# A change to a kernel

A Trainium2 kernel in raw Bass. Each change is traced through the code before it is run; then its result is given, and at the end why.

## The inputs

From the reference program:

~~~python
D_MODEL = 1024
BATCH = 1
SEQ = 512
DEPTH = 4
CHUNK = 64
N_MIXERS = 3
EPS = 1e-6
N_FOX = (DEPTH + 2) // 3
N_S5 = (DEPTH + 1) // 3
N_POOL = DEPTH // 3
FOX_HEADS = 16
FOX_HEAD_DIM = D_MODEL // FOX_HEADS
Q_BLOCK = 128
FOX_IN = 3 * D_MODEL + FOX_HEADS
FORGET_BIAS_CENTER = 3.0
S5_GROUP = 16
S5_GROUPS = D_MODEL // S5_GROUP
S5_STATE = 64
S5_DT_MIN = 1e-3
S5_DT_MAX = 1e-1
POOL_WINDOWS = (2, 4, 8, 16)
POOL_GROUPS = len(POOL_WINDOWS)
POOL_WIDTH = D_MODEL // POOL_GROUPS
D_FF = -(-8 * D_MODEL // (3 * 256)) * 256
F32 = jnp.float32
DEPTH_2 = 2
MLA_HEADS = 8
QK_NOPE_DIM = 64
QK_ROPE_DIM = 32
V_HEAD_DIM = 64
Q_LORA_RANK = 256
KV_LORA_RANK = 128
QK_HEAD_DIM = QK_NOPE_DIM + QK_ROPE_DIM
D_ATTN = MLA_HEADS * V_HEAD_DIM
ROPE_THETA = 10000.0
SSD_HEADS = 8
SSD_HEAD_DIM = 64
SSD_GROUPS = 2
SSD_STATE = 128
CONV_WIDTH = 4
CHUNK_2 = 128
D_SSD = SSD_HEADS * SSD_HEAD_DIM
D_CONV = D_SSD + 2 * SSD_GROUPS * SSD_STATE
D_MIX = D_ATTN + D_SSD
N_MOD = 6
def setup_inputs(seed=0):
    out = dict(first_inputs(seed))
    for name, value in second_inputs(seed + 1).items():
        if name != "x":
            out[name + "_2"] = value
    return out
def setup_inputs(seed=0):
    import zlib
    import numpy as np
    out = dict(_drawn_inputs(seed))
    spreads = {}
    factors = {'s5_a_re': 8.0,
     'pool_b': 8.0,
     'norm2_w_2': 2.722,
     'b_ada_2': 3.353,
     'q_a_norm_w_2': 8.0,
     'kv_a_norm_w_2': 8.0,
     'q_nope_norm_w_2': 8.0,
     'q_pe_norm_w_2': 8.0,
     'k_nope_norm_w_2': 8.0,
     'k_pe_norm_w_2': 8.0,
     'conv_b_2': 8.0,
     'd_skip_2': 3.04,
     'ssd_norm_w_2': 3.938}
    for name, (base, spread) in spreads.items():
        noise = np.random.default_rng([zlib.crc32(name.encode()), seed]).standard_normal(out[name].shape)
        drawn = base * np.exp(spread * noise) if base else spread * noise
        out[name] = __import__('jax').numpy.asarray(drawn.astype(out[name].dtype))
    for name, factor in factors.items():
        out[name] = (out[name] * factor).astype(out[name].dtype)
    return out
~~~

## The kernel

This version passes the check below. Parts that the changes do not touch are left out, as marked.

~~~python
from contextlib import ExitStack, contextmanager
import numpy as np
import concourse.bass as bass
from concourse import mybir
F32 = mybir.dt.float32
F32R = mybir.dt.float32r
BF16 = mybir.dt.bfloat16
I32 = mybir.dt.int32
ALU = mybir.AluOpType
ACT = mybir.ActivationFunctionType
AX = mybir.AxisListType
P = 128
S = 512
ST = S // P
D = 1024
DK = D // P
FF = 2816
FK = FF // P
EPS = 1e-6
FH = 16
G5, N5, C5 = 64, 64, 16
WINDOWS = (2, 4, 8, 16)
MH = 8
NOPE, ROPE = 64, 32
QH = NOPE + ROPE
# ... lines 26 to 30 left out
BIG = -1e30
SLOT = DK * 512
FH_K = FK // 2
# ... lines 34 to 39 left out
        self.sem = sem
        self.done = 0
    def at(self, n):
        return n + self.done
SEMAPHORES = """
    diag_ready rms_spread ada_in ada_summed ada_done
    w_hi_ready prod_done hi_ready
    h_ready turned sp_y sp_u sp_e sp_ln c_ready v_taken exp_ready pt_ready o_taken max_ready p_turned pv_done
    cm_ready q_staged k_staged ck_done logits_ready logits_taken quad_taken diff_ready pooled pads_clear
    biased s5_rows s5_step s5_loaded s5_act bin_ready cin_ready bt_ready bu_taken x_ready ct_ready5 y_taken
    b_turned c_turned bu_ready y_ready angles second_loaded sines conv_ready acs_ready
    cb_ready acsT_ready xdtd_ready bt_ready2 st_ready am_ready decay_ready xdt_ready l_ready sc_ready
# ... lines 52 to 58 stand in the diff
    return not isinstance(n, int) or n > 0
class Chain:
    def __init__(self, sem):
        self.sem, self.base, self.k = sem, 0, 0
    def __call__(self, eng, ins):
        self.k += 1
        ins.then_inc(self.sem, 1)
        eng.wait_ge(self.sem, self.base + self.k)
    @contextmanager
    def loop(self, eng, n, per):
# ... lines 69 to 75 left out
    at, n = {}, 0
    for name, rows in (("mix", 32), ("ffn", 32), ("final", 8), ("s5_d", 8), ("pool_b", 8), ("pool_s", 8)):
        at[name] = n
# ... lines 79 to 81 left out
        at[name] = n
        n += rows
    for name, rows in (("q_a", 4), ("kv_a", 2), ("conv_b", 16), ("ssd_n", 8), ("conv_w", 64), ("c", 8)):
        at[name] = n
# ... lines 86 to 88 left out
def shape_constants():
    ident = np.eye(P)
    rot = np.zeros((P, P))
    for i in range(ROPE // 2):
        rot[NOPE + ROPE // 2 + i, NOPE + i] = -1
        rot[NOPE + i, NOPE + ROPE // 2 + i] = 1
    last = np.zeros((P, P))
    last[P - 1] = 1
    future = np.where(np.arange(P)[None, :] > np.arange(P)[:, None], BIG, 0)
    half = (np.arange(P)[:, None] // N5 == (np.arange(P)[None, :] % 32) // C5).astype(float)
    rc = np.stack([1 / np.minimum(np.arange(16) + 1, w) for w in WINDOWS]).reshape(1, 64) * np.ones((P, 1))
    inv = (1.0 / (np.float32(10000.0) ** (np.arange(0, ROPE, 2, dtype=np.float32) / np.float32(ROPE)))).astype(np.float32)
    invc = np.zeros((P, 1))
    invc[NOPE:QH, 0] = np.tile(inv, 2)
# ... lines 103 to 109 stand in the diff
        n += v.shape[1]
    return at, np.concatenate(list(parts.values()), axis=1).astype(np.float32)
CONST_AT, CONSTS = shape_constants()
SPREAD = np.zeros((32, 2 * MH, QH), np.float32)
for _n in range(2 * MH):
    SPREAD[2 * _n, _n, :NOPE] = 1
    SPREAD[2 * _n + 1, _n, NOPE:] = 1
SPREAD = SPREAD.reshape(32, -1)
class Machine:
    def __init__(self, nc, ctx, d):
        self.nc, self.d, self.ctx = nc, d, ctx
        def sb(name, shape, dt=F32):
            return ctx.enter_context(nc.sbuf_tensor(name, shape, dt))
        base = nc.sbuf_base
        base = ((base() if callable(base) else base) + 31) // 32 * 32
        sb("arena", [P, (2 * DK + FK) * S + 4 * HALF_SLOT])
        def at(name, floats, shape, dt=F32):
            return nc.alloc_sbuf_tensor_at(name, shape, dt, offset=base + 4 * floats)
        self.h = at("hT", 0, [P, DK, S])
        self.act = at("act", DK * S, [P, FK, S])
        self.misc = at("misc", (DK + FK) * S, [P, 18 * S])
        self.h_hi = at("h_hi", 0, [P, DK, S], F32R)
        self.h_lo = at("h_lo", DK * S, [P, DK, S], F32R)
        self.a_hi = at("a_hi", 2 * DK * S, [P, FH_K, S], F32R)
        self.a_lo = at("a_lo", (2 * DK + FH_K) * S, [P, FH_K, S], F32R)
# ... lines 135 to 141 stand in the diff
        self.std = sb("std", [P, S])
        self.rstd = sb("rstd", [P, S])
        self.consts = sb("consts", [P, CONSTS.shape[1]])
        self.cols = sb("cols", [P, 384])
        self.mean_w = sb("mean_w", [P, P])
        self.ones = sb("ones", [P, P])
        self.identb = sb("identb", [P, P], BF16)
        self.futureb = sb("futureb", [P, P], BF16)
        self.pastb = sb("pastb", [P, P], BF16)
        self.eps = sb("eps", [P, 1])
# ... lines 152 to 161 left out
        self.gather = self.c("gather")
        self.spread = sb("spread", [32, 16 * QH])
        self.rowmask = sb("rowmask", [P, 4])
        self.ones16 = sb("ones16", [FH, S])
        self.small = sb("small", [P, 512])
        self.wf = sb("wf", [P, 2, DK, FH])
        self.mod = sb("mod", [P, 2, 48])
        self.tok_v = self.act[:, 0:8, :].rearrange("p a s -> p (a s)").rearrange("p (t d) -> p t d", t=ST)
        self.tok_out = self.act[:, 8:16, :].rearrange("p a s -> p (a s)").rearrange("p (t d) -> p t d", t=ST)
        self.ps = ctx.enter_context(nc.psum_tensor("ps", [P, 8, S], F32))
        self.w_in = [ctx.enter_context(nc.semaphore(f"w_in{i}")) for i in range(2)]
        self.chunk_done = ctx.enter_context(nc.semaphore("chunk_done"))
        self.counts = {name: Count(ctx.enter_context(nc.semaphore(name))) for name in SEMAPHORES}
        self.sem = {name: c.sem for name, c in self.counts.items()}
        self.dve = Chain(ctx.enter_context(nc.semaphore("dve_chain")))
        self.acts = Chain(ctx.enter_context(nc.semaphore("act_chain")))
        self.pool = Chain(ctx.enter_context(nc.semaphore("pool_chain")))
    def c(self, name):
        a, b = CONST_AT[name]
        return self.consts[:, a:b]
# ... lines 182 to 185 left out
    def at(self, name, n):
        return n + self.counts[name].done
    def loads(self, todo):
        def run(sp):
# ... lines 190 to 199 left out
    def load_one(self, sp, load, c0, j, slot, wait):
        aps = load(j, self.w[slot])
        if wait:
            sp.wait_ge(self.chunk_done, j + (c0 - 1))
        for dst, src in aps:
            sp.dma_start(dst, src).then_inc(self.w_in[slot], 32 // len(aps))
def finish(m, **totals):
    for name, n in totals.items():
        m.count(name).done += n
class Stage:
# ... lines 210 to 215 left out
    def vector(self, e): pass
    def scalar(self, e): pass
    def gpsimd(self, e): pass
    def end(self): pass
    def landed(self, pe, j, parity):
        if isinstance(j, int):
            pe.wait_ge(self.m.w_in[parity], 32 * ((self.c0 + j) // 2 + 1))
        else:
            i, u = j
            pe.wait_ge(self.m.w_in[parity], i * 32 + 32 * ((self.c0 + u) // 2 + 1))
# ... lines 226 to 241 left out
def val(j):
    return j if isinstance(j, int) else j[0] * 2 + j[1]
def par(j):
    return (j if isinstance(j, int) else j[1]) % 2
# ... lines 246 to 251 left out
            e.wait_ge(m.sem["sq_ready"], m.at("sq_ready", k + 1))
# ... lines 253 to 255 left out
            last.then_inc(m.sem["sq_used"], 1)
# ... lines 257 to 264 left out
                e.wait_ge(m.sem["sq_used"], m.at("sq_used", k - 1))
            nc.scalar.activation(m.sq[:, k % 2, :], m.x[:, k, :], ACT.Square).then_inc(m.sem["sq_ready"], 1)
        e.wait_ge(m.sem["sq_used"], m.at("sq_used", DK))
        nc.scalar.activation(m.rms[:], m.ps[:, 7, 0:ST], ACT.Sqrt, bias=m.eps[:, 0:1]).then_inc(m.sem["std_ready"], 1)
    def vector(self, e):
        m, nc = self.m, self.m.nc
        e.wait_ge(m.sem["std_ready"], m.at("std_ready", 1))
        m.dve(e, nc.vector.reciprocal(m.rms[:], m.rms[:]))
        for t in range(ST):
            nc.vector.tensor_scalar(m.diag[:, t, :], m.c("ident"), m.rms[:, t:t + 1], None, ALU.mult).then_inc(m.sem["diag_ready"], 1)
        e.wait_ge(m.sem["rms_spread"], m.at("rms_spread", 1))
    def end(self):
        finish(self.m, sq_ready=DK, sq_used=DK, std_ready=1, diag_ready=ST, rms_spread=1)
# ... lines 278 to 285 left out
                e.wait_ge(m.sem["h_scaled"], m.at("h_scaled", k + 1))
# ... lines 287 to 289 left out
    def vector(self, e):
        m, nc = self.m, self.m.nc
        self.stats.vector(e)
        out = m.sem["h_scaled" if self.shift else "h_ready"]
        for k in range(DK):
            nc.vector.scalar_tensor_tensor(self.dst(k), m.x[:, k, :], self.gain(k), m.ps[:, 6, :], ALU.mult, ALU.mult).then_inc(out, 1)
    def dst(self, k):
        return self.m.h[:, k, :]
    def end(self):
        self.stats.end()
        finish(self.m, h_ready=DK)
        if self.shift:
            finish(self.m, h_scaled=DK)
class GateUp(Stage):
# ... lines 304 to 308 left out
        self.src = w.rearrange("(k p) n -> p k n", p=P)
# ... lines 310 to 312 left out
    def tensor(self, e):
        m, nc = self.m, self.m.nc
        h_ready, taken = m.count("h_ready"), m.count("pair_taken")
# ... lines 316 to 330 left out
    def scalar(self, e):
        m, nc = self.m, self.m.nc
        taken, half = m.count("pair_taken"), m.count("half_ready")
# ... lines 334 to 342 left out
    def vector(self, e):
        m, nc = self.m, self.m.nc
        taken, half = m.count("pair_taken"), m.count("half_ready")
# ... lines 346 to 357 left out
    def end(self):
        if self.norm:
            self.norm.end()
        finish(self.m, pair_taken=self.n, half_ready=self.n)
class Project(Stage):
    def __init__(self, m, w, src, gate=None, turn=None, tok=None):
        super().__init__(m)
        self.tok = tok if tok is not None else m.tok_out
        self.srcs, self.gate, self.turn = src, gate, turn
# ... lines 367 to 372 left out
    def tensor(self, e):
        m, nc = self.m, self.m.nc
        taken = m.count("out_taken")
        if self.turn:
            for k in range(self.turn):
# ... lines 378 to 380 left out
                    last = nc.tensor.transpose(m.ps[:, 4 + k % 4, t * P:(t + 1) * P], self.tok[:, t, k * P:(k + 1) * P], m.c("ident"))
                last.then_inc(m.sem["turned"], 1)
        def chunk(j):
            slot = (self.c0 + par(j)) % 2
            self.landed(e, j, slot)
            if not (isinstance(j, int) and j < 2):
                e.wait_ge(taken.sem, val(j) + (taken.done - 1))
# ... lines 388 to 393 left out
            last.then_inc(m.chunk_done, 1)
        pairs(e, self.n, 2, chunk)
    def vector(self, e):
        m, nc = self.m, self.m.nc
        taken = m.count("out_taken")
        for k in range(self.turn or 0):
            e.wait_ge(m.sem["turned"], m.at("turned", k + 1))
            nc.vector.tensor_copy(m.h[:, k, :], m.ps[:, 4 + k % 4, :]).then_inc(m.sem["h_ready"], 1)
        def chunk(j):
            e.wait_ge(m.chunk_done, val(j) + (self.c0 + 1))
# ... lines 404 to 407 left out
            last.then_inc(taken.sem, 1)
        for j in range(self.n):
            chunk(j)
    def end(self):
        finish(self.m, out_taken=self.n, h_ready=self.turn or 0, turned=self.turn or 0)
class Softplus:
    def __init__(self, m, y, a, b, out):
        self.m, self.y, self.a, self.b, self.out = m, y, a, b, out
    def scalar(self, e):
# ... lines 417 to 419 left out
        nc.scalar.activation(self.a, self.a, ACT.Exp, scale=-1.0).then_inc(m.sem["sp_e"], 1)
# ... lines 421 to 434 left out
    def end(self):
        finish(self.m, sp_y=1, sp_e=1, sp_u=1, sp_ln=1)
class FoxV(Stage):
# ... lines 438 to 446 left out
    def tensor(self, e):
        m, nc = self.m, self.m.nc
        self.norm.tensor(e)
        for j in range(2):
            slot = (self.c0 + j) % 2
# ... lines 452 to 454 left out
                e.wait_ge(m.sem["sp_y"], m.at("sp_y", 1))
            for k in range(DK):
                if j == 0:
                    e.wait_ge(m.sem["h_ready"], m.at("h_ready", k + 1))
                for t in range(ST):
                    last = nc.tensor.matmul(m.ps[:, 4 * j + t, :], m.h[:, k, t * P:(t + 1) * P], v[:, k, :], start=k == 0, stop=k == DK - 1)
# ... lines 461 to 471 stand in the diff
        for j in range(2):
            e.wait_ge(m.chunk_done, self.c0 + j + 1)
# ... lines 474 to 479 stand in the diff
        e.wait_ge(m.chunk_done, self.c0 + 1)
        nc.vector.tensor_scalar(self.sp.y, m.ps[0:FH, 4, :], m.small[0:FH, self.l:self.l + 1], -1.0, ALU.add, ALU.mult).then_inc(m.sem["sp_y"], 1)
# ... lines 482 to 493 stand in the diff
        if j >= lag:
            return p, j - lag
        return (p - 1 if isinstance(p, int) else (p[0], p[1] - 1)), j - lag + self.per
    def s(self, p, j):
        return val(p) * self.per + j
    def setup_views(self):
        m = self.m
        v = m.misc
        self.lg = [v[:, i * S:(i + 1) * S] for i in (8, 9)]
        self.pb = [v[:, i * S:(i + 1) * S] for i in (10, 11)]
        self.pt = [v[:, i * S:(i + 1) * S] for i in (12, 13)]
        self.nm = m.small[:, 100:104]
        self.rs = m.small[:, 104:108]
        self.ri = m.small[:, 108:110]
    def logits(self, e, p, j):
        m, nc, s, t = self.m, self.m.nc, self.s(p, j), j % ST
        if due(s - 1):
            e.wait_ge(m.sem[self.taken], m.at(self.taken, s - 1))
        q, k = self.q(p, j), self.k(p, j)
        nc.tensor.matmul(m.ps[:, 4 + j % 2, 0:(t + 1) * P], q[:, t * P:(t + 1) * P], k[:, 0:(t + 1) * P], start=True, stop=False)
        nc.tensor.matmul(m.ps[:, 4 + j % 2, t * P:(t + 1) * P], m.identb[:], m.futureb[:], start=False, stop=True).then_inc(m.sem["logits_ready"], 1)
    def turn(self, e, p, j):
        m, nc, s, t = self.m, self.m.nc, self.s(p, j), j % ST
        e.wait_ge(m.sem["exp_ready"], m.at("exp_ready", s + 1))
        if due(s):
            e.wait_ge(m.sem["pt_ready"], m.at("pt_ready", s))
        for b in range(t + 1):
            last = nc.tensor.transpose(m.ps[:, 6, b * P:(b + 1) * P], self.pb[j % 2][:, b * P:(b + 1) * P], m.c("ident"))
        last.then_inc(m.sem["p_turned"], 1)
    def times_v(self, e, p, j):
        m, nc, s, t = self.m, self.m.nc, self.s(p, j), j % ST
        e.wait_ge(m.sem["pt_ready"], m.at("pt_ready", s + 1))
        if due(s):
            e.wait_ge(m.sem["o_taken"], m.at("o_taken", s))
# ... lines 528 to 530 left out
        last.then_inc(m.sem["pv_done"], 1)
    def exp(self, e, p, j):
        m, nc, s, t = self.m, self.m.nc, self.s(p, j), j % ST
        n = (t + 1) * P
        e.wait_ge(m.sem["max_ready"], m.at("max_ready", s + 1))
        if due(s - 1):
            e.wait_ge(m.sem["p_turned"], m.at("p_turned", s - 1))
        last = nc.scalar.activation(self.pb[j % 2][:, 0:n], self.logit_src(j)[:, 0:n], ACT.Exp, bias=self.nm[:, j % 4:j % 4 + 1],
                                    scale=self.scale, accum_out=self.rs[:, j % 4:j % 4 + 1])
        last.then_inc(m.sem["exp_ready"], 1)
    def copy_turned(self, e, p, j):
        m, nc, s, t = self.m, self.m.nc, self.s(p, j), j % ST
        e.wait_ge(m.sem["p_turned"], m.at("p_turned", s + 1))
        if due(s - 1):
            e.wait_ge(m.sem["pv_done"], m.at("pv_done", s - 1))
        nc.scalar.activation(self.pt[j % 2][:, 0:(t + 1) * P], m.ps[:, 6, 0:(t + 1) * P], ACT.Copy).then_inc(m.sem["pt_ready"], 1)
    def output(self, e, p, j):
        m, nc, s, t = self.m, self.m.nc, self.s(p, j), j % ST
        e.wait_ge(m.sem["pv_done"], m.at("pv_done", s + 1))
        m.dve(e, nc.vector.reciprocal(self.ri[:, j % 2:j % 2 + 1], self.rs[:, j % 4:j % 4 + 1]))
        nc.vector.tensor_scalar(self.out(p, j), m.ps[:, 7, (j % 2) * 64:(j % 2) * 64 + 64], self.ri[:, j % 2:j % 2 + 1], None, ALU.mult).then_inc(m.sem["o_taken"], 1)
    def run(self, e, chain, per, now, later, prologue):
# ... lines 553 to 569 left out
                    unit((i, 1 + u))
        for p in range(1 + 2 * n2, self.units):
            unit(p)
        for j in range(max(lag for lag, _ in later)):
            for lag, piece in later:
                if j < lag:
                    piece(e, *self.prev(self.units, j, lag))
# ... lines 577 to 698 stand in the diff
        self.norm, self.dst = norm, dst
        self.n = w.shape[1] // 512
        self.wv = w.rearrange("(k p) n -> p k n", p=P)
    def load(self, j, slot):
        return [(slot[:, 0:DK * 512].rearrange("p (k n) -> p k n", k=DK), self.wv[:, :, bass.ds(j * 512, 512)])]
    def tensor(self, e):
        m, nc = self.m, self.m.nc
        self.norm.tensor(e)
        for j in range(self.n):
            slot = (self.c0 + j) % 2
# ... lines 709 to 717 left out
            last.then_inc(m.chunk_done, 1)
# ... lines 719 to 721 left out
    def copies(self, e):
        m, nc = self.m, self.m.nc
        for j in range(self.n):
            e.wait_ge(m.chunk_done, self.c0 + j + 1)
            nc.scalar.activation(self.dst(j), m.ps[:, 4 * (j % 2):4 * (j % 2) + 4, :], ACT.Copy).then_inc(m.sem["quad_taken"], 1)
    def vector(self, e):
        self.norm.vector(e)
    def end(self):
        self.norm.end()
        finish(self.m, quad_taken=self.n)
class PoolMix(Stage):
# ... lines 733 to 738 left out
    def gpsimd(self, e):
        m = self.m
        m.nc.gpsimd.memset(m.misc[:, 0:4 * 544], 0.0).then_inc(m.sem["pads_clear"], 1)
    def tensor(self, e):
# ... lines 743 to 754 left out
        last.then_inc(m.chunk_done, 1)
    def scalar(self, e):
        m, nc = self.m, self.m.nc
        self.norm.scalar(e)
        for o in range(DK):
            if o < DK - 1:
                e.wait_ge(m.sem["pooled"], m.at("pooled", o + 1))
            else:
                e.wait_ge(m.chunk_done, self.c0 + 1)
            nc.scalar.activation(m.act[:, 8 + o, :], m.ps[:, o, :], ACT.Identity, bias=m.col("pool_b", o)).then_inc(m.sem["biased"], 1)
    def vector(self, e):
# ... lines 766 to 768 left out
        e.wait_ge(m.sem["pads_clear"], m.at("pads_clear", 1))
        bufs = [m.misc[:, i * 1088:(i + 1) * 1088].rearrange("p (a n) -> p a n", a=2) for i in range(2)]
        for g, w in enumerate(WINDOWS):
# ... lines 772 to 781 left out
            m.dve(e, nc.vector.tensor_tensor(dst[:, :, 0:16], a[:, :, 16:32], m.c("rc")[:, 16 * g:16 * g + 16].rearrange("p (a n) -> p a n", a=1).broadcast_to([P, 2, 16]), ALU.mult))
            nc.vector.scalar_tensor_tensor(dst[:, :, 16:512], a[:, :, 32:528], 1.0 / w, hg[:, :, 16:512], ALU.mult, ALU.subtract)
            nc.vector.tensor_tensor(dst[:, :, 0:16], dst[:, :, 0:16], hg[:, :, 0:16], ALU.subtract).then_inc(m.sem["diff_ready"], 1)
# ... lines 785 to 789 left out
    def end(self):
        self.norm.end()
        finish(self.m, pads_clear=1, diff_ready=4, pooled=DK - 1, biased=DK)
# ... lines 793 to 800 left out
    def vector(self, e): pass
    def end(self):
        finish(self.m, h_ready=DK)
def s5_buffers(m):
    v = {}
    at = 0
# ... lines 807 to 813 left out
class S5Prepare(Stage):
# ... lines 815 to 826 left out
    def tensor(self, e):
# ... lines 828 to 830 left out
        src = (b["a0"][0:32, 0:128], b["a0"][0:32, 128:256], b["a1"][0:32, 0:128])
        for i in range(3):
            last = nc.tensor.transpose(m.ps[:, 5, 32 * i:32 * i + 32], src[i], m.c("ident")[0:32, 0:32])
        last.then_inc(m.sem["turned"], 1)
# ... lines 835 to 858 left out
        e.wait_ge(m.sem["turned"], m.at("turned", 1))
# ... lines 860 to 866 left out
        for part in TURN_PARTS:
# ... lines 868 to 913 left out
    def end(self):
        finish(self.m, s5_loaded=16 * 7, s5_rows=1, turned=1, s5_step=2, s5_act=2)
# ... lines 916 to 928 left out
    def vector(self, e):
        self.prepare.rows(e)
        self.norm.vector(e)
        self.prepare.vector(e)
    def end(self):
        super().end()
        self.prepare.end()
class S5Scan(Stage):
# ... lines 937 to 945 left out
                last = nc.tensor.transpose(m.ps[:, 6, i * P:(i + 1) * P], self.tin()[i], m.c("ident"))
# ... lines 947 to 950 left out
                last = nc.tensor.transpose(m.ps[:, 7, i * P:(i + 1) * P], self.tin()[2 + i], m.c("ident"))
# ... lines 952 to 1022 left out
    def vector(self, e):
# ... lines 1024 to 1027 left out
        half = m.c("half").rearrange("p (r g c) -> p r g c", r=4, g=2)
# ... lines 1029 to 1031 left out
        def prep_b(q):
            for i, k in enumerate(("bbr", "bbi")):
                src = b[k].rearrange("p (i g c) -> p i g c", i=32, g=1)[:, bass.ds(q * 4, 4), :, :].broadcast_to([P, 4, 2, C5])
# ... lines 1035 to 1037 left out
            for i, k in enumerate(("btr", "bti")):
                src = m.ps[:, 6, i * P:(i + 1) * P].rearrange("p (a n) -> p a n", a=1).broadcast_to([P, 4, P])
                last = tt(b[k].rearrange("p (r n) -> p r n", r=4), rowm, src, ALU.mult)
            last.then_inc(m.sem["bt_ready"], 1)
        def prep_c(q):
            for i, k in enumerate(("cr", "ci")):
                src = b[k].rearrange("p (q a n) -> p q a n", q=8, a=1)[:, bass.ds(q, 1), :, :].rearrange("p q a n -> p (q a) n").broadcast_to([P, 2, N5])
# ... lines 1045 to 1048 left out
            stt(ct[1], m.ps[:, 7, P:2 * P], -1.0, m.c("half"), ALU.mult, ALU.mult).then_inc(m.sem["ct_ready5"], 1)
# ... lines 1050 to 1091 left out
    def end(self):
        n = 4 * DK
        finish(self.m, bin_ready=DK, cin_ready=DK, b_turned=DK, c_turned=DK, bt_ready=DK, ct_ready5=DK, bu_ready=n, bu_taken=n,
               x_ready=n, y_ready=n, y_taken=DK)
# ... lines 1096 to 1125 left out
    def vector(self, e):
        m, nc = self.m, self.m.nc
        e.wait_ge(m.sem["ada_done"], m.at("ada_done", self.n))
        flat = m.mod[:, :, :].rearrange("p l n -> p (l n)")[:, self.first:self.first + self.n]
        b = COL["b_ada"] + self.first
        m.dve(e, nc.vector.tensor_tensor(flat, m.ps[:, 4, 0:self.n], m.cols[:, b:b + self.n], ALU.add))
    def end(self):
        finish(self.m, ada_in=16 * self.n, ada_summed=self.n, ada_done=self.n)
class SecondSetup(Stage):
    def sync(self, e):
        m, d = self.m, self.m.d
        ld = m.count("second_loaded")
        with m.nc.allow_non_contiguous_dma(reason="short parameter vectors"):
# ... lines 1139 to 1146 left out
            for h in range(2):
                src = d["d_skip_2"].rearrange("l (t h) -> h (l t)", h=2)[h:h + 1, :].broadcast_to([64, 8])
# ... lines 1149 to 1166 left out
        for part in TURN_PARTS:
# ... lines 1168 to 1180 left out
    def end(self):
        finish(self.m, second_loaded=16 * 17, angles=1, sines=2)
# ... lines 1183 to 1196 left out
    def gpsimd(self, e):
        m = self.m
        m.nc.gpsimd.memset(self.pad[:, :, 0:3], 0.0).then_inc(m.sem["pads_clear"], 1)
# ... lines 1200 to 1229 left out
        e.wait_ge(m.sem["pads_clear"], m.at("pads_clear", 1))
# ... lines 1231 to 1255 left out
    def end(self):
        self.norm.end()
        self.sp.end()
        finish(self.m, quad_taken=4, conv_ready=8, pads_clear=1)
# ... lines 1260 to 1282 left out
        ident = m.c("ident")
        tr, mm = nc.tensor.transpose, nc.tensor.matmul
        ps = m.ps
# ... lines 1286 to 1300 left out
        for i, src in enumerate((self.dt, self.acs)):
# ... lines 1302 to 1306 left out
        mm(ps[:, 1, 0:32], m.c("last"), self.acsT, start=True, stop=True).then_inc(m.sem["last_spread"], 1)
# ... lines 1308 to 1416 left out
            ts(self.am[h % 2], self.acs, m.c("ident")[0:MH, h:h + 1], None, ALU.mult).then_inc(m.sem["am_ready"], 1)
# ... lines 1418 to 1456 left out
    def end(self):
        finish(self.m, cb_done=2, bt_done=2, xt_done=ST, acs_ready=1, cb_ready=2, rows_turned=1, acsT_ready=1, last_spread=1,
               xdtd_ready=ST - 1, bt_ready2=2, st_ready=ST - 1, st_done=ST - 1, am_ready=MH, decay_ready=1, xdt_ready=ST, l_ready=MH,
               bc_ready=MH, bm_ready=MH, sc_ready=MH, cth_ready=MH, y_gated=4, yh_done=MH, ysq_ready=4, ysq_used=4,
               a_ready=1, cd_ready=1, dec_arg=1, e_ready=MH, ystd_ready=2)
class LatentUp(Stage):
# ... lines 1463 to 1470 left out
        self.tok_v = mi[:, 4 * S:8 * S].rearrange("p (t n) -> p t n", t=ST)
        self.rs = [m.std, m.rstd]
        self.tmp = [mi[0:QH, 8 * S:9 * S], mi[0:QH, 9 * S:10 * S]]
        self.stat = mi[0:32, 10 * S:11 * S]
# ... lines 1475 to 1481 left out
        mm, ps = nc.tensor.matmul, m.ps
# ... lines 1483 to 1485 left out
        slot = self.c0 % 2
# ... lines 1487 to 1521 left out
            mm(ps[0:QH, 2 + n % 2, :], m.spread[:, n * QH:(n + 1) * QH], self.stat, start=True, stop=True).then_inc(m.sem["stat_spread"], 1)
# ... lines 1523 to 1564 left out
    def gpsimd(self, e):
        m, nc = self.m, self.m.nc
        for h in range(MH):
            nc.gpsimd.tensor_copy(self.item(MH + h)[NOPE:QH], self.kpe).then_inc(m.sem["kpe_copied"], 1)
        for n in range(self.ITEMS):
            e.wait_ge(m.sem["rot_done"], m.at("rot_done", n + 1))
            nc.gpsimd.tensor_tensor(self.item(n), self.item(n), m.rope[0:QH, 0, :], ALU.mult).then_inc(m.sem["cos_done"], 1)
# ... lines 1572 to 1595 left out
    def end(self):
        n = self.ITEMS
        finish(self.m, lsq_ready=3, lsq_used=3, raw_taken=n, raw_ready=n, lat_ready=3, lv_taken=ST, lv_done=ST - 1, stat_ready=1, normed=n,
               stat_spread=n, isq_ready=n, isq_used=n, rot_taken=n, rot_done=n, lstd_ready=2, kpe_copied=MH, stat_std=1, cos_done=n)
class LatentAttention(Attention):
    units = MH
    per = ST
    scale = 1.0
# ... lines 1604 to 1610 left out
    def q(self, p, j):
        return self.qs[par(p)]
    def k(self, p, j):
        return self.m.act[0:QH, bass.ds(val(p) + 12, 1), :].rearrange("p a s -> p (a s)")
    def v(self, p, j, b):
        return self.up.tok_v[:, b, bass.ds(val(p) * 64, 64)]
    def out(self, p, j):
        return self.tok[:, j, bass.ds(val(p) * 64, 64)]
    def tensor(self, e):
        m = self.m
        def now(p, j):
            if j == 0:
                e.wait_ge(m.sem["q_staged"], m.at("q_staged", val(p) + 1))
            self.logits(e, p, j)
        self.run(e, None, 0, now, [(1, self.turn), (2, self.times_v)], lambda: None)
    def logit_src(self, j):
        return self.m.ps[:, 4 + j % 2, :]
    def stage(self, e, p):
        m, nc = self.m, self.m.nc
        src = m.act[0:QH, bass.ds(val(p) + 4, 1), :].rearrange("p a s -> p (a s)")
        nc.scalar.activation(self.qs[par(p)], src, ACT.Copy, scale=QH ** -0.5).then_inc(m.sem["q_staged"], 1)
    def scalar(self, e):
        def now(p, j):
            self.exp(e, p, j)
            if j == 2 and not (isinstance(p, int) and p == self.units - 1):
                self.stage(e, p + 1 if isinstance(p, int) else (p[0], p[1] + 1))
        self.run(e, None, 0, now, [(1, self.copy_turned)], lambda: self.stage(e, 0))
    def vector(self, e):
        m, nc = self.m, self.m.nc
        def now(p, j):
            s, n = self.s(p, j), (j + 1) * P
            e.wait_ge(m.sem["logits_ready"], m.at("logits_ready", s + 1))
            nc.vector.tensor_reduce(self.nm[:, j % 4:j % 4 + 1], m.ps[:, 4 + j % 2, 0:n], AX.X, ALU.max, negate=True).then_inc(m.sem["max_ready"], 1)
        self.run(e, m.dve, self.per, now, [(2, self.output)], lambda: None)
    def end(self):
        self.finish_steps()
        finish(self.m, q_staged=self.units)
# ... lines 1648 to 1675 left out
    def end(self):
        self.stats.end()
        finish(self.m, h_ready=DK, h_scaled=DK, hi_ready=DK)
class Split(Stage):
# ... lines 1680 to 1693 left out
    def ahead(self, e, j, engine):
# ... lines 1695 to 1703 left out
        nxt = (j + 1 if isinstance(j, int) else (j[0], j[1] + 1)) if own else 0
# ... lines 1705 to 1723 left out
    def end(self):
        finish(self.m, prod_done=self.n, w_hi_ready=self.n - self.off() + (1 if self.after else 0))
# ... lines 1726 to 1759 left out
    def gpsimd(self, e):
        if self.ada:
            self.ada.gpsimd(e)
# ... lines 1763 to 1792 left out
    def end(self):
        super().end()
        if self.ada:
            self.ada.end()
        if self.norm:
            self.norm.end()
        finish(self.m, pair_taken=self.n, half_ready=self.n)
# ... lines 1800 to 1829 left out
    def end(self):
        super().end()
        finish(self.m, out_taken=self.n)
class Setup(Stage):
# ... lines 1834 to 1867 left out
    def gpsimd(self, e):
        m, nc = self.m, self.m.nc
        r = m.count("filled")
        nc.gpsimd.memset(m.act[:, 8, 0:384], 0.0).then_inc(r.sem, 1)
        for n, (buf, value) in enumerate(((m.mean_w, 1.0 / D), (m.ones, 1.0), (m.eps, EPS), (m.ones16, 1.0))):
            e.wait_ge(r.sem, n + 1)
            nc.gpsimd.memset(buf[:], value).then_inc(r.sem, 1)
    def tensor(self, e):
        m, nc = self.m, self.m.nc
        moved, taken = m.count("turned"), m.count("turn_taken")
# ... lines 1878 to 1894 left out
    def vector(self, e):
        m, nc = self.m, self.m.nc
        moved, taken = m.count("turned"), m.count("turn_taken")
# ... lines 1898 to 1902 left out
        for k in range(DK):
            e.wait_ge(moved.sem, moved.at(k + 1))
            nc.vector.tensor_copy(m.x[:, k, :], m.ps[:, k % 4, :]).then_inc(taken.sem, 1)
        e.wait_ge(moved.sem, moved.at(DK + 1))
        nc.vector.tensor_copy(m.cols[:], m.ps[:, 4, 0:384]).then_inc(taken.sem, 1)
    def end(self):
        finish(self.m, turned=DK + 1, turn_taken=DK + 1, x_loaded=16, params_loaded=16 * 21, filled=5)
class Store(Stage):
    def tensor(self, e):
        m, nc = self.m, self.m.nc
        moved, taken = m.count("turned"), m.count("turn_taken")
        for t in range(ST):
            for f in range(2):
                n = 2 * t + f
                if n >= 4:
                    e.wait_ge(taken.sem, taken.at(n - 3))
# ... lines 1919 to 1921 left out
    def vector(self, e):
        m, nc = self.m, self.m.nc
        moved, taken = m.count("turned"), m.count("turn_taken")
        for n in range(8):
            e.wait_ge(moved.sem, moved.at(n + 1))
            nc.vector.tensor_copy(m.act[:, n, :], m.ps[:, n % 4, :]).then_inc(taken.sem, 1)
    def sync(self, e):
        m = self.m
        taken, stored = m.count("turn_taken"), m.count("stored")
        out = m.d["out"].rearrange("a (t p) (f n) -> (a t) f p n", p=P, f=2)
        for n in range(8):
            e.wait_ge(taken.sem, taken.at(n + 1))
# ... lines 1934 to 1942 left out
    def vector(self, e): self.norm.vector(e)
    def end(self): self.norm.end()
# ... lines 1945 to 1983 left out
def swiglu(m, out, gate_up, down, norm, gate=None, units=None):
    parts = []
    for half in range(2):
        ada = AdaUnits(m, units + half * (FH_K + 1), FH_K + 1) if units is not None else None
        parts += [SplitGateUp(m, gate_up, half, None if half else norm, ada), SplitDown(m, down, half, gate)]
    for a, b in zip(parts, parts[1:]):
        a.after, b.before = b, a
    out += parts
def plan(m, d):
    out = []
    for l in range(4):
        mix = Norm(m, lambda k, l=l: m.col("mix", 8 * l + k))
# ... lines 1996 to 2002 stand in the diff
            out.append(S5Scan(m))
            out.append(GateUp(m, d["s5_w_glu"][0], D, Gelu(m), glu=True))
        else:
            out.append(PoolMix(m, mix))
        swiglu(m, out, d["ffn_w_gate_up"][l], d["ffn_w_down"][l], SplitNorm(m, lambda k, l=l: m.col("ffn", 8 * l + k)),
               units=l * 2 * (FH_K + 1))
    out.append(FinalNorm(m, Norm(m, lambda k: m.col("final", k))))
# ... lines 2010 to 2030 left out
def kernel(**inputs):
# ... lines 2032 to 2041 left out
    d["spread"] = nc.dram_tensor("in_spread", SPREAD.shape, F32, kind="ExternalInput").ap()
# ... lines 2043 to 2047 left out
~~~

## The check

Each version is built for the chip and then run in the instruction-level simulator with its race detector on. The run must end, and the outputs must be finite and agree with the reference within bounds. A version can fail by a data race, a semaphore race, a deadlock, NaN or inf, wrong values, a read of memory that it has not written, or a refusal by the build. The simulator fills memory that was never written with NaN and refuses most reads of bytes that still belong to an earlier tile.

## Change 1, to the kernel above

~~~diff
--- before.py
+++ after.py
@@ -52,7 +52,7 @@
     cth_ready y_gated ysq_ready cb_done bt_done last_spread dec_arg bc_ready bm_ready ysq_used e_ready yh_done
     a_ready rows_turned cd_ready xt_done st_done ystd_ready lsq_ready raw_taken lat_ready lv_taken stat_ready
     normed isq_ready rot_taken lsq_used raw_ready isq_used kpe_copied lv_done rot_done lstd_ready stat_std
-    cos_done stat_spread ct_ready filled sq_ready sq_used std_ready h_scaled pair_taken half_ready out_taken
+    cos_done stat_spread c_high p_scaled o_done sum_ready filled sq_ready sq_used std_ready h_scaled pair_taken half_ready out_taken
     x_loaded params_loaded turn_taken stored
 """.split()
 def due(n):
@@ -103,7 +103,9 @@
     gather = np.zeros((P, 62))
     gather[:NOPE, 30] = 1 / NOPE
     gather[NOPE:QH, 31] = 1 / ROPE
-    parts = dict(gather=gather, ident=ident, rot=rot, last=last, future=future, past=future.T, half=half, rc=rc, inv=invc)
+    sel = np.zeros((P, FH))
+    sel[:FH] = sel[32:32 + FH] = -np.eye(FH)
+    parts = dict(sel=sel, gather=gather, ident=ident, rot=rot, last=last, future=future, past=future.T, half=half, rc=rc, inv=invc)
     at, n = {}, 0
     for k, v in parts.items():
         at[k] = (n, n + v.shape[1])
@@ -135,7 +137,9 @@
         w0 = (2 * DK + FK) * S
         self.w_hi = [at(f"w_hi{i}", w0 + i * HALF_SLOT, [P, HALF_SLOT], F32R) for i in range(2)]
         self.w_lo = [at(f"w_lo{i}", w0 + (2 + i) * HALF_SLOT, [P, HALF_SLOT], F32R) for i in range(2)]
+        self.chl = at("chl", (DK + FK + 17) * S, [64, S], F32R)
         self.x = sb("xT", [P, DK, S])
+        self.sel = sb("sel", [64, FH], F32R)
         self.w = [sb(f"w{i}", [P, SLOT]) for i in range(2)]
         self.sg = sb("sg", [P, 2, 2, S])
         self.sq = sb("sq", [P, 2, S])
@@ -461,11 +465,6 @@
                 if j == 0:
                     f = nc.tensor.matmul(m.ps[0:FH, 4, :], m.wf[:, self.l, k, :], m.h[:, k, :], start=k == 0, stop=k == DK - 1)
             (f if j == 0 else last).then_inc(m.chunk_done, 1)
-        e.wait_ge(m.sem["c_ready"], m.at("c_ready", 1))
-        e.wait_ge(m.sem["v_taken"], m.at("v_taken", 1))
-        for t in range(ST):
-            last = nc.tensor.transpose(m.ps[:, 0, t * FH:(t + 1) * FH], m.misc[0:FH, 16 * S + t * P:16 * S + (t + 1) * P], m.c("ident")[0:FH, 0:FH])
-        last.then_inc(m.sem["turned"], 1)
     def scalar(self, e):
         m, nc = self.m, self.m.nc
         self.norm.scalar(e)
@@ -474,6 +473,13 @@
             nc.scalar.activation(m.tok_v[:, :, j * 512:(j + 1) * 512], m.ps[:, 4 * j:4 * j + 4, :], ACT.Copy).then_inc(m.sem["v_taken"], 1)
             if j == 0:
                 self.sp.scalar(e)
+        e.wait_ge(m.sem["c_ready"], m.at("c_ready", 1))
+        e.wait_ge(m.sem["pads_clear"], m.at("pads_clear", 1))
+        m.acts(e, nc.scalar.activation(m.sel[:], m.c("sel")[0:64, :], ACT.Copy))
+        nc.scalar.activation(m.chl[0:FH, :], m.misc[0:FH, 16 * S:17 * S], ACT.Copy).then_inc(m.sem["c_high"], 1)
+    def gpsimd(self, e):
+        m = self.m
+        m.nc.gpsimd.memset(m.misc[0:64, 17 * S:18 * S], 0.0).then_inc(m.sem["pads_clear"], 1)
     def vector(self, e):
         m, nc = self.m, self.m.nc
         self.norm.vector(e)
@@ -482,12 +488,12 @@
         e.wait_ge(m.sem["sp_y"], m.at("sp_y", 1))
         self.sp.vector(e)
         nc.vector.tensor_tensor_scan(m.misc[0:FH, 16 * S:17 * S], m.ones16[0:FH, :], self.sp.out, 0.0, ALU.mult, ALU.subtract).then_inc(m.sem["c_ready"], 1)
-        e.wait_ge(m.sem["turned"], m.at("turned", 1))
-        nc.vector.tensor_copy(m.small[:, 16:16 + ST * FH], m.ps[:, 0, 0:ST * FH]).then_inc(m.sem["ct_ready"], 1)
+        e.wait_ge(m.sem["c_high"], m.at("c_high", 1))
+        m.dve(e, nc.vector.tensor_tensor(m.chl[32:32 + FH, :], m.misc[0:FH, 16 * S:17 * S], m.chl[0:FH, :].bitcast(F32), ALU.subtract))
     def end(self):
         self.norm.end()
         self.sp.end()
-        finish(self.m, v_taken=2, c_ready=1, turned=1, ct_ready=1)
+        finish(self.m, v_taken=2, c_ready=1, c_high=1, pads_clear=1)
 class Attention(Stage):
     taken = "exp_ready"
     def prev(self, p, j, lag):
@@ -577,122 +583,168 @@
     def finish_steps(self):
         n = self.units * self.per
         finish(self.m, logits_taken=n, logits_ready=n, exp_ready=n, pt_ready=n, p_turned=n, o_taken=n, pv_done=n, max_ready=n)
-class FoxAttention(Attention):
-    n = units = FH // 2
-    per = 2 * ST
-    scale = 1.0
-    taken = "logits_taken"
+class FoxAttention(Stage):
+    n = FH // 2
     def __init__(self, m, l):
         super().__init__(m)
-        self.l = l
         self.wv = m.d["fox_w_in"][l].rearrange("(k p) n -> p k n", p=P)
-        self.setup_views()
         v = m.misc
         self.qs = [v[:, i * S:(i + 1) * S] for i in (0, 1)]
         self.ks = [v[:, i * S:(i + 1) * S] for i in (2, 3)]
-        self.ck = [[v[:, (4 + 2 * i + h) * S:(5 + 2 * i + h) * S] for h in range(2)] for i in range(2)]
-        self.cm = [v[0:FH, i * S:(i + 1) * S] for i in (14, 15)]
-        self.c16 = v[0:FH, 16 * S:17 * S]
+        start = [0, 128, 384, 768]
+        self.pb = [[v[:, (4 + 3 * i) * S + start[t]:(4 + 3 * i) * S + start[t] + (t + 1) * P] for t in range(ST)] for i in range(2)]
+        self.pt = [v[:, (10 + 3 * i) * S:(10 + 3 * i) * S + 1280] for i in range(2)]
+        self.nm, self.rs, self.ri = m.small[:, 100:108], m.small[:, 108:116], m.small[:, 116:124]
+    PT_AT = [0, 512, 1024, 896]
     def load(self, j, slot):
         v = slot[:, 0:DK * 256].rearrange("p (k g n) -> p k g n", k=DK, g=2)
         return [(v[:, :, g, :], self.wv[:, :, bass.ds(j * P + g * D, P)]) for g in range(2)]
-    def q(self, p, j):
-        h = j // ST * 64
-        return self.qs[par(p)][h:h + 64, :]
-    def k(self, p, j):
-        h = j // ST * 64
-        return self.ks[par(p)][h:h + 64, :]
-    def v(self, p, j, b):
-        return self.m.tok_v[:, b, bass.ds(val(p) * P + (j // ST) * 64, 64)]
-    def out(self, p, j):
-        return self.m.tok_out[:, j % ST, bass.ds(val(p) * P + (j // ST) * 64, 64)]
-    def logit_src(self, j):
-        return self.lg[j % 2]
-    def nxt(self, p):
-        return p + 1 if isinstance(p, int) else (p[0], p[1] + 1)
+    def stat(self, buf, s, t):
+        i = 4 * (s % 2) + t
+        return buf[:, i:i + 1]
     def project(self, e, p, ks):
         m, nc = self.m, self.m.nc
-        slot = (self.c0 + par(p)) % 2
+        if p >= self.n:
+            return
+        slot = (self.c0 + p) % 2
         v = m.w[slot][:, 0:DK * 256].rearrange("p (k g n) -> p k g n", k=DK, g=2)
         for k in ks:
             if k == 0:
                 self.landed(e, p, slot)
+                if p:
+                    e.wait_ge(m.sem["q_staged"], m.at("q_staged", p))
+                    e.wait_ge(m.sem["k_staged"], m.at("k_staged", p))
             for g in range(2):
                 last = nc.tensor.matmul(m.ps[:, g, :], v[:, k, g, :], m.h[:, k, :], start=k == 0, stop=k == DK - 1)
             if k == DK - 1:
                 last.then_inc(m.chunk_done, 1)
-    def spread(self, e, p):
-        m, nc = self.m, self.m.nc
-        e.wait_ge(m.sem["cm_ready"], m.at("cm_ready", val(p) + 1))
-        for h in range(2):
-            last = nc.tensor.matmul(m.ps[:, 2 + h, :], m.ones[0:FH, :], self.cm[h], start=True, stop=True)
-        last.then_inc(m.sem["ck_done"], 1)
+    def logits(self, e, s, t):
+        m, nc, i = self.m, self.m.nc, ST * s + t
+        p, h, n = s // 2, 64 * (s % 2), (t + 1) * P
+        if t == 0 and s % 2 == 0:
+            e.wait_ge(m.sem["q_staged"], m.at("q_staged", p + 1))
+            e.wait_ge(m.sem["k_staged"], m.at("k_staged", p + 1))
+        if i >= 2:
+            e.wait_ge(m.sem["exp_ready"], m.at("exp_ready", i - 1))
+        out = m.ps[:, 2 + t % 2, 0:n]
+        nc.tensor.matmul(out, m.sel[:, s:s + 1].broadcast_to([64, P]), m.chl[:, 0:n], start=True, stop=False)
+        nc.tensor.matmul(out, self.qs[p % 2][h:h + 64, t * P:n], self.ks[p % 2][h:h + 64, 0:n], start=False, stop=False)
+        nc.tensor.matmul(m.ps[:, 2 + t % 2, t * P:n], m.identb[:], m.futureb[:], start=False, stop=True).then_inc(m.sem["logits_ready"], 1)
+    def turn(self, e, s, t):
+        m, nc, i = self.m, self.m.nc, ST * s + t
+        e.wait_ge(m.sem["p_scaled"], m.at("p_scaled", i + 1))
+        if t == 0 and s:
+            e.wait_ge(m.sem["pt_ready"], m.at("pt_ready", 3 * s))
+        for b in range(t + 1):
+            at = self.PT_AT[b] + (t - b) * P
+            last = nc.tensor.transpose(m.ps[:, 4 + at // S, at % S:at % S + P], self.pb[s % 2][t][:, b * P:(b + 1) * P], m.c("ident"))
+        if t == ST - 1:
+            last.then_inc(m.sem["p_turned"], 1)
+    def times_v(self, e, s):
+        m, nc = self.m, self.m.nc
+        e.wait_ge(m.sem["pt_ready"], m.at("pt_ready", 3 * (s + 1)))
+        if s % 2 == 0 and s:
+            e.wait_ge(m.sem["o_taken"], m.at("o_taken", s // 2))
+        h = 64 * (s % 2)
+        for b in range(ST):
+            n = (ST - b) * P
+            last = nc.tensor.matmul(m.ps[h:h + 64, 7, b * P:S], m.tok_v[:, b, s * 64:s * 64 + 64], self.pt[s % 2][:, self.PT_AT[b]:self.PT_AT[b] + n], start=b == 0, stop=b == ST - 1)
+        last.then_inc(m.sem["pv_done"], 1)
     def tensor(self, e):
         m = self.m
-        split = {0: (0, 1), 1: (2, 3), 2: (4,), 3: (5,), 4: (6,), 5: (7,)}
-        def prologue():
-            self.project(e, 0, range(DK))
-            self.spread(e, 0)
-        def now(p, j):
-            if j == 0:
-                e.wait_ge(m.sem["q_staged"], m.at("q_staged", val(p) + 1))
-                e.wait_ge(m.sem["k_staged"], m.at("k_staged", val(p) + 1))
-            self.logits(e, p, j)
-            if not (isinstance(p, int) and p == self.units - 1):
-                self.project(e, self.nxt(p), split.get(j, ()))
-                if j == 6:
-                    self.spread(e, self.nxt(p))
-        self.run(e, None, 0, now, [(1, self.turn), (2, self.times_v)], prologue)
-    def stage_act(self, e, p):
-        m, nc = self.m, self.m.nc
-        e.wait_ge(m.chunk_done, val(p) + (self.c0 + 1))
-        nc.scalar.activation(self.qs[par(p)], m.ps[:, 0, :], ACT.Copy, scale=64 ** -0.5)
-        e.wait_ge(m.sem["ck_done"], m.at("ck_done", val(p) + 1))
-        for h in range(2):
-            last = nc.scalar.activation(self.ck[par(p)][h], m.ps[:, 2 + h, :], ACT.Copy)
-        last.then_inc(m.sem["q_staged"], 1)
+        self.project(e, 0, range(DK))
+        for s in range(FH):
+            pieces = ((0,), (1,), (2,), (3,)) if s % 2 == 0 else ((4, 5), (6, 7), (), ())
+            for t in range(ST):
+                self.logits(e, s, t)
+                if t == 0 and s >= 2:
+                    self.times_v(e, s - 2)
+                self.project(e, s // 2 + 1, pieces[t])
+                if s:
+                    self.turn(e, s - 1, t)
+        self.times_v(e, FH - 2)
+        for t in range(ST):
+            self.turn(e, FH - 1, t)
+        self.times_v(e, FH - 1)
+    def stage_q(self, e, p):
+        m, nc = self.m, self.m.nc
+        e.wait_ge(m.chunk_done, self.c0 + p + 1)
+        if p >= 2:
+            e.wait_ge(m.sem["logits_ready"], m.at("logits_ready", 2 * ST * (p - 1)))
+        nc.scalar.activation(self.qs[p % 2], m.ps[:, 0, :], ACT.Copy, scale=64 ** -0.5).then_inc(m.sem["q_staged"], 1)
+    def stage_k(self, e, p):
+        m, nc = self.m, self.m.nc
+        e.wait_ge(m.chunk_done, self.c0 + p + 1)
+        if p >= 2:
+            e.wait_ge(m.sem["logits_ready"], m.at("logits_ready", 2 * ST * (p - 1)))
+        nc.vector.tensor_copy(self.ks[p % 2], m.ps[:, 1, :]).then_inc(m.sem["k_staged"], 1)
+    def turned(self, e, s, copy, part):
+        m = self.m
+        e.wait_ge(m.sem["p_turned"], m.at("p_turned", s + 1))
+        if s >= 2:
+            e.wait_ge(m.sem["pv_done"], m.at("pv_done", s - 1))
+        n = 256 if part == 2 else S
+        copy(self.pt[s % 2][:, part * S:part * S + n], m.ps[:, 4 + part, 0:n]).then_inc(m.sem["pt_ready"], 1)
     def scalar(self, e):
-        def now(p, j):
-            self.exp(e, p, j)
-            if j == 6 and not (isinstance(p, int) and p == self.units - 1):
-                self.stage_act(e, self.nxt(p))
-        self.run(e, None, 0, now, [(1, self.copy_turned)], lambda: self.stage_act(e, 0))
-    def masked_c(self, e, p):
-        m, nc = self.m, self.m.nc
-        if due(val(p)):
-            e.wait_ge(m.sem["ck_done"], m.at("ck_done", val(p)))
-        for h in range(2):
-            last = nc.vector.tensor_scalar(self.cm[h], self.c16, m.c("ident")[0:FH, bass.ds(val(p) * 2 + h, 1)], None, ALU.mult)
-        last.then_inc(m.sem["cm_ready"], 1)
-    def stage_dve(self, e, p):
-        m, nc = self.m, self.m.nc
-        e.wait_ge(m.chunk_done, val(p) + (self.c0 + 1))
-        nc.vector.tensor_copy(self.ks[par(p)], m.ps[:, 1, :]).then_inc(m.sem["k_staged"], 1)
-    def vector(self, e):
-        m, nc = self.m, self.m.nc
-        def prologue():
-            self.masked_c(e, 0)
-            self.stage_dve(e, 0)
-        def now(p, j):
-            s, t, n = self.s(p, j), j % ST, (j % ST + 1) * P
-            if j == 0:
-                e.wait_ge(m.sem["q_staged"], m.at("q_staged", val(p) + 1))
-            e.wait_ge(m.sem["logits_ready"], m.at("logits_ready", s + 1))
-            if due(s - 1):
-                e.wait_ge(m.sem["exp_ready"], m.at("exp_ready", s - 1))
-            cq = m.small[:, bass.ds(val(p) * 2 + (16 + t * FH + j // ST), 1)]
-            nc.vector.scalar_tensor_tensor(self.lg[j % 2][:, 0:n], m.ps[:, 4 + j % 2, 0:n], cq, self.ck[par(p)][j // ST][:, 0:n], ALU.add, ALU.subtract).then_inc(m.sem["logits_taken"], 1)
-            e.wait_ge(m.sem["logits_taken"], m.at("logits_taken", s + 1))
-            nc.vector.tensor_reduce(self.nm[:, j % 4:j % 4 + 1], self.lg[j % 2][:, 0:n], AX.X, ALU.max, negate=True).then_inc(m.sem["max_ready"], 1)
-            if not (isinstance(p, int) and p == self.units - 1):
-                if j == 4:
-                    self.masked_c(e, self.nxt(p))
-                if j == 6:
-                    self.stage_dve(e, self.nxt(p))
-        self.run(e, m.dve, self.per, now, [(2, self.output)], prologue)
-    def end(self):
-        self.finish_steps()
-        finish(self.m, q_staged=self.n, k_staged=self.n, cm_ready=self.n, ck_done=self.n)
+        m, nc = self.m, self.m.nc
+        copy = lambda out, src: nc.scalar.activation(out, src, ACT.Copy)
+        self.stage_q(e, 0)
+        for s in range(FH):
+            for t in range(ST):
+                i = ST * s + t
+                e.wait_ge(m.sem["max_ready"], m.at("max_ready", i + 1))
+                if s >= 2:
+                    e.wait_ge(m.sem["p_turned"], m.at("p_turned", s - 1))
+                nc.scalar.activation(self.pb[s % 2][t], m.ps[:, 2 + t % 2, 0:(t + 1) * P], ACT.Exp, bias=self.stat(self.nm, s, t),
+                                     accum_out=self.stat(self.rs, s, t)).then_inc(m.sem["exp_ready"], 1)
+                if s % 2 and t == 1 and s // 2 + 1 < self.n:
+                    self.stage_q(e, s // 2 + 1)
+            if s:
+                self.turned(e, s - 1, copy, 1)
+        self.turned(e, FH - 1, copy, 1)
+    def gpsimd(self, e):
+        m, nc = self.m, self.m.nc
+        for i in range(ST * FH):
+            s, t = divmod(i, ST)
+            e.wait_ge(m.sem["sum_ready"], m.at("sum_ready", i + 1))
+            nc.gpsimd.tensor_scalar(self.pb[s % 2][t], self.pb[s % 2][t], self.stat(self.ri, s, t), None, ALU.mult).then_inc(m.sem["p_scaled"], 1)
+    def vector(self, e):
+        m, nc = self.m, self.m.nc
+        copy = nc.vector.tensor_copy
+        def reciprocal(i):
+            s, t = divmod(i, ST)
+            e.wait_ge(m.sem["exp_ready"], m.at("exp_ready", i + 1))
+            if s >= 2:
+                e.wait_ge(m.sem["p_scaled"], m.at("p_scaled", i - 7))
+            nc.vector.reciprocal(self.stat(self.ri, s, t), self.stat(self.rs, s, t)).then_inc(m.sem["sum_ready"], 1)
+        def output(p):
+            e.wait_ge(m.sem["pv_done"], m.at("pv_done", 2 * p + 2))
+            copy(m.act[:, 8 + p, :], m.ps[:, 7, :]).then_inc(m.sem["o_taken"], 1)
+        self.stage_k(e, 0)
+        for s in range(FH):
+            for t in range(ST):
+                i = ST * s + t
+                e.wait_ge(m.sem["logits_ready"], m.at("logits_ready", i + 1))
+                if s >= 2:
+                    e.wait_ge(m.sem["exp_ready"], m.at("exp_ready", i - 7))
+                nc.vector.tensor_reduce(self.stat(self.nm, s, t), m.ps[:, 2 + t % 2, 0:(t + 1) * P], AX.X, ALU.max, negate=True).then_inc(m.sem["max_ready"], 1)
+                if i:
+                    reciprocal(i - 1)
+                if s % 2 and t == 1 and s // 2 + 1 < self.n:
+                    self.stage_k(e, s // 2 + 1)
+            if s >= 2 and s % 2:
+                output(s // 2 - 1)
+            if s:
+                self.turned(e, s - 1, copy, 0)
+                self.turned(e, s - 1, copy, 2)
+        reciprocal(ST * FH - 1)
+        self.turned(e, FH - 1, copy, 0)
+        self.turned(e, FH - 1, copy, 2)
+        output(self.n - 1)
+    def end(self):
+        n = ST * FH
+        finish(self.m, logits_ready=n, exp_ready=n, max_ready=n, sum_ready=n, p_scaled=n, p_turned=FH, pt_ready=3 * FH, pv_done=FH, o_taken=self.n,
+               q_staged=self.n, k_staged=self.n)
 class Linear(Stage):
     def __init__(self, m, w, norm, dst):
         super().__init__(m)
@@ -1996,7 +2048,7 @@
         if l % 3 == 0:
             out.append(FoxV(m, l // 3, mix))
             out.append(FoxAttention(m, l // 3))
-            out.append(Project(m, d["fox_w_out"][l // 3], lambda k: m.h[:, k, :], turn=DK))
+            out.append(Project(m, d["fox_w_out"][l // 3], lambda k: m.act[:, 8 + k, :]))
         elif l == 1:
             four = lambda j: m.act[:, 4 * j:4 * j + 4, :]
             out.append(S5In(m, d["s5_w_in"][0], mix, four))
~~~

### Trace

1. The hunks.
- Semaphores: `ct_ready` goes; `c_high p_scaled o_done sum_ready` come.
- Constants: `sel` [128,16], −I at rows 0:16 and 32:48.
- Buffers: `chl` [64,512] F32R at float offset (8+22+17)·512; `sel` [64,16] F32R.
- FoxV.tensor: the transposes of c and the waits on `c_ready`, `v_taken` go.
- FoxV.scalar/gpsimd: copies into `sel` and `chl[0:16]`; memset of `misc[0:64, 17S:18S]`.
- FoxV.vector: subtract into `chl[32:48]`; `finish` updated.
- FoxAttention rewritten: banks 0,1 projection, 2,3 logits, 4 to 6 transposes, 7 output.
- plan: Project reads `m.act[:, 8+k, :]` with no turn.

2. Aliasing. `misc` starts at (8+22)·512, so `chl` covers exactly `misc[0:64, 17S:18S]`. Partitions 16:32 and 48:64 are written only by the memset under the name `misc`, yet the logits matmul reads all 64 under the name `chl`. ScalarE waits on `pads_clear` before its copy. VectorE waits on `c_high`, which follows it. The order holds. Whether a write under `misc` counts as written for `chl`, the Trainium skill does not say; this stays an open risk.

3. Operand legality in FoxV. The subtract has both SBUF inputs at partition 0, so the start-partition check NCC_IBIR297 described in the Trainium skill, "VectorE: DVE Perf Modes", is met. Only the output starts at 32. VectorE reads c after its own scan: `c_high` follows ScalarE's wait on `c_ready`, attached to the scan. That orders it.

4. Removed waits in FoxV.tensor. `v_taken` guarded only the removed transposes into bank 0. The next writer of bank 0 is `project` in the next stage; the stage barrier lines are left out.

5. SBUF layout. `pb[0]` spans 4S to 4S+1280 (768+512), `pb[1]` starts at 7S = 4S+1536. `pt[0]` starts at 10S, `pt[1]` at 13S and ends at 13S+1280, below c at 16S. No overlap. `small` columns 100:124 are new extents inside 512.

6. Logits group. The first matmul has `sel[:, s:s+1].broadcast_to([64, P])` as stationary, F32R with `chl` F32R, and gives −(c_hi+c_lo) per key. The dropped c_q term is constant per row and cancels in softmax. The second uses rows h:h+64; for odd s that is row tile 64, right after a matmul on row tile 0 into the same bank 2+t%2. The Trainium skill, "PSUM — Partial Sum Buffer", states that different row tiles may not access one bank at once and that this raises a collision. No semaphore separates these two matmuls. For s=1, t=0 this is a possible bank conflict. A zero-step stationary in float32r is also a possible build refusal; no printed line settles it.

7. Bank 2/3 reuse. Logits i waits `exp_ready` ≥ i−1, so exp i−2, the last reader of that bank, is complete. Exp waits `max_ready` ≥ i+1, so the reduce and the exp never overlap. Closed for i=2 (≥1) and i=63 (≥62).

8. Transposes. PT_AT places b=0 at 0:512 (bank 4), b=1 at 512:896, b=3 at 896:1024 (bank 5), b=2 at 1024:1280 (bank 6). Everything copied is written. `turn(s,0)` waits `pt_ready` ≥ 3s.

9. Is `pt_ready` met unambiguously? Two engines increment it: VectorE twice and ScalarE once per head. Waits are 3s and 3(s+1). Increments of head s need `p_turned` ≥ s+1, raised by `turn(s,3)`, after PE's wait on 3s. So count 3s can only be made of heads below s. `times_v(s−2)` at (s,0) waits 3(s−1), before `turn(s−1,·)` is issued. Unambiguous. Copies read banks 4 and 6 on VectorE, 5 on ScalarE: distinct banks.

10. Deadlock walk. PE at s=1: logits(1,0) needs exp 2 (≥3); turn(0,0) needs `p_scaled` ≥ 1, from reciprocal(0), issued after reduce 1. turn(0,3) needs reciprocal(3), issued after reduce 4, whose logits (1,0) is already issued. At s=2: logits(2,0), i=8, needs `q_staged`, `k_staged` ≥ 2, staged at (1,1) after `chunk_done`, raised by pieces (6,7) at (1,1). ScalarE exp 8 needs `p_turned` ≥ 1, raised at the end of PE's s=1. `times_v(0)` needs 3 copies, issued at the end of s=1 on both engines. No cycle so far.

11. Output of a pair. `times_v(2)` is issued at PE (4,0) and waits `o_taken` ≥ 1. `output(s//2−1)` runs at the end of odd s ≥ 3: s=3 gives output(0), waiting `pv_done` ≥ 2, from `times_v(1)` at PE (3,0). Good. s=15 gives output(6), needing `pv_done` ≥ 14 from `times_v(13)` at (15,0). The tail: `times_v(14)` waits `pt_ready` ≥ 45 and `o_taken` ≥ 7, both raised by VectorE at the end of s=15. turn(15,3) needs reciprocal(63), issued next. output(7) needs 16. `o_taken` totals 7+1 = 8 = `self.n`. Odd `times_v(3)` writes partitions 64:128 after `times_v(2)` has passed the same wait.

12. Accumulation in bank 7. b=0 starts over all 512 columns of two quadrants; later blocks add on b·128:512. The odd head's start clears only quadrants 2,3. Partition layout head·64+d matches `act[:, 8+p]` as k-chunk p; `tok_v` is act 0:8, untouched.

13. Projection banks. `project(p)` at k=0 waits staged ≥ p. `project(1)` at (0,0) waits ≥ 1, after logits waited the same. `qs[p%2]` rewrite waits `logits_ready` ≥ 8(p−1): for p=2, the 8 logits of pair 0. Closed.

14. Statistics. `nm` slot rewrite at i waits exp i−8 (≥ i−7). `ri` rewrite waits `p_scaled` ≥ i−7. `rs` and `pb` rewrite by exp i waits `p_turned` ≥ s−1, which follows `p_scaled` of head s−2, then `sum_ready`, then the reciprocal. GpSimd reads `pb` after `sum_ready`, which follows `exp_ready`. `pt[s%2]` rewrite waits `pv_done` ≥ s−1. All chains close.

15. Same-engine neighbours. VectorE's final `chl` write is chained by `m.dve`. ScalarE's `sel` copy is chained by `m.acts`. GpSimd's neighbouring in-place scalings touch disjoint ranges. Exp's `accum_out` carries its increment to the reciprocal. No unguarded read found.

16. Producer dtype. The memset writes plain F32 into bytes that a float32r matmul consumes, while ScalarE and VectorE write them as F32R. Whether the build demands float32r producers, the Trainium skill does not say. The deliberate routing of `sel` through a ScalarE copy into an F32R tensor shows that producer dtype was treated as mattering; the memset does not follow that route.

17. Weighing. Semaphore counts, layout and arithmetic close. Three points stay open. A build refusal on the float32r matmul (zero-step stationary, F32 memset producer) would come first but is not shown. The alias read of step 2 is ordered by `pads_clear`. The row-tile pair of step 6 breaks a stated rule: for odd heads, a row-0 matmul and a row-64 matmul write one bank back to back with no wait between them. This is the only printed breach of a stated rule, first met at s=1, t=0, so the forecast is a PSUM bank conflict.

Verdict before the run: it fails with a data race (chance of passing: 36 in 100).

### Result

The version read memory that it had not written, or went out of bounds.

~~~text
RuntimeError: Attempt to read data for sbuf tensor chl_60 (id: 18) accessed memory that's potentially conflicting with
  - misc_51 (line 129, 
~~~

## Why change 1 failed

Another version passed the same check. Against the failing version:

~~~diff
--- before.py
+++ after.py
@@ -137,9 +137,9 @@
         w0 = (2 * DK + FK) * S
         self.w_hi = [at(f"w_hi{i}", w0 + i * HALF_SLOT, [P, HALF_SLOT], F32R) for i in range(2)]
         self.w_lo = [at(f"w_lo{i}", w0 + (2 + i) * HALF_SLOT, [P, HALF_SLOT], F32R) for i in range(2)]
-        self.chl = at("chl", (DK + FK + 17) * S, [64, S], F32R)
+        self.chl = at("chl", (DK + FK + 17) * S, [P, S], F32R)
         self.x = sb("xT", [P, DK, S])
-        self.sel = sb("sel", [64, FH], F32R)
+        self.sel = sb("sel", [P, FH], F32R)
         self.w = [sb(f"w{i}", [P, SLOT]) for i in range(2)]
         self.sg = sb("sg", [P, 2, 2, S])
         self.sq = sb("sq", [P, 2, S])
@@ -475,11 +475,11 @@
                 self.sp.scalar(e)
         e.wait_ge(m.sem["c_ready"], m.at("c_ready", 1))
         e.wait_ge(m.sem["pads_clear"], m.at("pads_clear", 1))
-        m.acts(e, nc.scalar.activation(m.sel[:], m.c("sel")[0:64, :], ACT.Copy))
+        m.acts(e, nc.scalar.activation(m.sel[:], m.c("sel"), ACT.Copy))
         nc.scalar.activation(m.chl[0:FH, :], m.misc[0:FH, 16 * S:17 * S], ACT.Copy).then_inc(m.sem["c_high"], 1)
     def gpsimd(self, e):
         m = self.m
-        m.nc.gpsimd.memset(m.misc[0:64, 17 * S:18 * S], 0.0).then_inc(m.sem["pads_clear"], 1)
+        m.nc.gpsimd.memset(m.chl[:].bitcast(F32), 0.0).then_inc(m.sem["pads_clear"], 1)
     def vector(self, e):
         m, nc = self.m, self.m.nc
         self.norm.vector(e)
@@ -627,7 +627,7 @@
         if i >= 2:
             e.wait_ge(m.sem["exp_ready"], m.at("exp_ready", i - 1))
         out = m.ps[:, 2 + t % 2, 0:n]
-        nc.tensor.matmul(out, m.sel[:, s:s + 1].broadcast_to([64, P]), m.chl[:, 0:n], start=True, stop=False)
+        nc.tensor.matmul(out, m.sel[:, s:s + 1].broadcast_to([P, P]), m.chl[:, 0:n], start=True, stop=False)
         nc.tensor.matmul(out, self.qs[p % 2][h:h + 64, t * P:n], self.ks[p % 2][h:h + 64, 0:n], start=False, stop=False)
         nc.tensor.matmul(m.ps[:, 2 + t % 2, t * P:n], m.identb[:], m.futureb[:], start=False, stop=True).then_inc(m.sem["logits_ready"], 1)
     def turn(self, e, s, t):
~~~

`chl` sits at float offset (8+22+17)·512, the bytes of `misc[0:64, 17S:18S]`. GpSimd clears them as `memset(m.misc[0:64, 17 * S:18 * S], 0.0)`, so they belong to `misc`. Only `m.chl[0:FH, :]` and `m.chl[32:32 + FH, :]` are then written as `chl`. Partitions 16:32 and 48:64, 32 of the 64, stay with `misc`. The message names `chl_60` and `misc_51` but no instruction. The printed code has two readers of `chl`. The subtract reads only `m.chl[0:FH, :]`, so the reader of those partitions is the first logits matmul, on `m.chl[:, 0:n]`, first at s=0, t=0.

The rule comes from the check's description and the message: most reads of bytes last written under another tensor's name are refused. A semaphore does not transfer them.

The repair line is `memset(m.chl[:].bitcast(F32), 0.0)`. It writes the zeros, now over all 128 partitions of the widened `chl`, under the name that is read, so for this fault it only satisfies the checker. By the code a chip would find zeros there, ordered by `pads_clear` (not run).

The trace's second fault, a 64-row matmul at row 0 followed by one at row 64 in one bank, is absent in that form from the passing version: `broadcast_to([P, P])` with the `[P, S]` `chl` makes the first matmul span 128 rows. The Trainium skill, "PSUM — Partial Sum Buffer", says writes from different row tiles of one tiling mode to one bank collide. The failing pair was not run.

The trace in hindsight. Step 2 located the bytes, then stopped at "the Trainium skill does not say; this stays an open risk". The check's description decides it: the simulator refuses most reads of bytes that still belong to an earlier tile. Step 17 dismissed the point with "The alias read of step 2 is ordered by `pads_clear`", assuming that ordering settles ownership. Its claim that the row-tile pair is "the only printed breach of a stated rule" is false: the alias read breaks the rule that the check states. The memset names `m.misc` while the matmul reads 64 partitions of `m.chl`. That read comes at s=0, t=0 on every schedule, before step 6's pair at s=1, t=0, which step 6 itself called only "possible".

Steps 6 and 16 feared a build refusal. The failing version built with both the zero-step stationary and the F32 memset.

Step 11 says VectorE raises `pt_ready` ≥ 45. That count also needs ScalarE's bank 5 copy of head 14.

To carry over. When a change places a new tensor over an existing one with `alloc_sbuf_tensor_at`, list every partition that each of its readers covers and check that each was last written under the new name, padding included. A semaphore that orders a write made under the old name does not satisfy the simulator.
